# A change to a kernel

A Trainium2 kernel in raw Bass for eight cores. Each change is traced through the code before it is run; then its result is given, and at the end why.

## The inputs

From the reference program:

~~~python
D_MODEL = 2048
BATCH = 4
SEQ = 4096
DEPTH = 1
POOL_WIDTH = D_MODEL // 2
POOL_WINDOWS = (2, 4, 8, 16)
N_POOL_GROUPS = len(POOL_WINDOWS)
POOL_GROUP = POOL_WIDTH // N_POOL_GROUPS
CONV_WIDTH = D_MODEL // 2
CONV_KERNEL = 31
D_FF = ((8 * D_MODEL // 3 + 255) // 256) * 256
N_BRANCHES = 2
IN_WIDTH = POOL_WIDTH + 2 * CONV_WIDTH + N_BRANCHES * D_MODEL
FFN_RESIDUAL_WEIGHT = 0.5
EPS = 1e-6
kernel_name = "gated_pool_conformer_macaron_block"
def setup_inputs(seed: int = 0) -> dict:
    key = jax.random.key(seed)
    ks = jax.random.split(key, 24)
    f32 = jnp.float32
    def nrm(k, shape, fan_in, scale=1.0):
        return (jax.random.normal(k, shape, f32) * (scale * fan_in ** -0.5)).astype(f32)
    def gain(k, shape):
        return (1.0 + 0.02 * jax.random.normal(k, shape, f32)).astype(f32)
    L = DEPTH
    return {
        "x": jax.random.normal(ks[0], (BATCH, SEQ, D_MODEL), f32),
        "ffn1_norm": gain(ks[1], (L, D_MODEL)),
        "ffn1_w_in": nrm(ks[2], (L, D_MODEL, 2 * D_FF), D_MODEL),
        "ffn1_w_out": nrm(ks[3], (L, D_FF, D_MODEL), D_FF),
        "mix_norm": gain(ks[4], (L, D_MODEL)),
        "w_in": nrm(ks[5], (L, D_MODEL, IN_WIDTH), D_MODEL),
        "b_in": (0.02 * jax.random.normal(ks[6], (L, IN_WIDTH), f32)).astype(f32),
        "pool_w_grp": nrm(ks[7], (L, N_POOL_GROUPS, POOL_GROUP, POOL_GROUP), POOL_GROUP),
        "pool_scale": gain(ks[8], (L, POOL_WIDTH)),
        "pool_w_proj": nrm(ks[9], (L, POOL_WIDTH, D_MODEL), POOL_WIDTH),
        "conv_dw": nrm(ks[10], (L, CONV_KERNEL, CONV_WIDTH), CONV_KERNEL),
        "conv_b": (0.02 * jax.random.normal(ks[11], (L, CONV_WIDTH), f32)).astype(f32),
        "conv_ln_g": gain(ks[12], (L, CONV_WIDTH)),
        "conv_ln_b": (0.02 * jax.random.normal(ks[13], (L, CONV_WIDTH), f32)).astype(f32),
        "conv_w_proj": nrm(ks[14], (L, CONV_WIDTH, D_MODEL), CONV_WIDTH),
        "w_out": nrm(ks[15], (L, D_MODEL, D_MODEL), D_MODEL),
        "ffn2_norm": gain(ks[16], (L, D_MODEL)),
        "ffn2_w_in": nrm(ks[17], (L, D_MODEL, 2 * D_FF), D_MODEL),
        "ffn2_w_out": nrm(ks[18], (L, D_FF, D_MODEL), D_FF),
        "final_norm": gain(ks[19], (D_MODEL,)),
    }
~~~

## The kernel

This version passes the check below. Parts that the changes do not touch are left out, as marked.

~~~python
from collections import deque
from contextlib import ExitStack
import numpy as np
import concourse.bass as bass
import concourse.mybir as mybir
from concourse.bass_utils import run_bass_kernel_spmd
F32 = mybir.dt.float32
BF16 = mybir.dt.bfloat16
F16 = mybir.dt.float16
AF = mybir.ActivationFunctionType
ALU = mybir.AluOpType
D = 2048
DFF = 5632
NKD = D // 128
# ... lines 15 to 18 left out
TB = 1024
TA = TB + HALO
# ... lines 21 to 24 left out
KCONV = 31
INW = POOLW + 2 * CONVW + 2 * D
EPS = 1e-6
NBANK = 8
NRAW = 3
PE, ACT, DVE, POOL, SP = "tensor", "scalar", "vector", "gpsimd", "sync"
# ... lines 31 to 34 left out
C_NF = C_N3 + NKD
# ... lines 36 to 40 left out
C_CVK = C_LNB + 8
C_EPS = C_CVK + 8 * KCONV
# ... lines 43 to 47 left out
XB0 = 0
YB0 = 59136
CV0 = 116480
SM0 = 124800
TL0 = 132992
BIGB = 172544
class Buf:
    __slots__ = ("name", "w", "r", "alias")
    def __init__(self, name):
        self.name = name
        self.w = None
        self.r = []
        self.alias = ()
class Prog:
    def __init__(self, nc, stack):
        self.nc = nc
        self.stack = stack
        self.q = {e: [] for e in ENGS}
        self.sems = {}
        self.cnt = {}
        self.seen = {e: {} for e in ENGS}
        for e in ENGS:
            self.newsem(e)
    def newsem(self, key):
        self.sems[key] = self.stack.enter_context(self.nc.semaphore("s_" + str(key)))
        self.cnt[key] = 0
        return key
    def _deps(self, eng, reads, writes):
        need = {}
        def add(tok):
# ... lines 78 to 102 left out
    def op(self, eng, fn, reads=(), writes=(), semkey=None, incval=1):
        waits = self._deps(eng, reads, writes)
        key = semkey if semkey is not None else eng
# ... lines 106 to 108 left out
        sem = sems[key]
        def emit(e, waits=waits, fn=fn, sem=sem, incval=incval):
            for k, v in waits:
                e.wait_ge(sems[k], v)
            fn(e).then_inc(sem, incval)
# ... lines 114 to 120 left out
    def wait_for(self, eng, bufs):
        waits = self._deps(eng, bufs, ())
        sems = self.sems
        def emit(e, waits=waits):
            for k, v in waits:
                e.wait_ge(sems[k], v)
        self.q[eng].append(emit)
    def emit_all(self):
        with self.nc.Block() as block:
            for ename in ENGS:
                lst = self.q[ename]
# ... lines 132 to 137 left out
class Unit:
    __slots__ = ("ap", "bufs")
    def __init__(self, ap, bufs):
        self.ap, self.bufs = ap, bufs
class Weights:
    def __init__(self, P, raw, dr, plan, staged):
        self.P, self.raw, self.dr = P, raw, dr
        self.plan = plan
        self.staged = staged
        self.asked = []
        self.units = []
        self.pos = 0
        self.ends = []
        self.freed = 0
        self.gate = None
        self.half = [Buf(f"raw{i}") for i in range(2 * NRAW)]
        self.semk = {e: [P.newsem(f"raw{e}{i}") for i in range(2 * NRAW)] for e in (POOL, SP)}
    def fits(self, key):
        size = 2 if key[0].startswith("ffn") or key[0] == "w_in" else 1
        lo = self.pos + (self.pos % size)
        old = self.ends[self.freed - 1] if self.freed else 0
        return lo + size - old <= 2 * NRAW, lo, size
    def send(self, key):
        name, idx = key
        _, lo, size = self.fits(key)
# ... lines 163 to 167 left out
        dst = self.raw[:, 2048 * h:2048 * h + n]
        bufs = self.half[h:h + size]
        if name in self.staged:
            assert self.staged[name][idx].w is not None
            self.P.op(SP, lambda e: e.dma_start(out=dst, in_=src), reads=[self.staged[name][idx]], writes=bufs,
                      semkey=self.semk[SP][h], incval=16)
        else:
            if self.gate is not None and self.units:
                self.P.wait_for(POOL, self.gate)
                self.gate = None
            self.P.op(POOL, lambda e: e.dma_start(out=dst, in_=src), writes=bufs, semkey=self.semk[POOL][h],
# ... lines 179 to 185 left out
    def get(self, name, idx):
        n = len(self.asked)
        self.asked.append((name, idx))
        if self.plan is None:
            self.send((name, idx))
        else:
            assert self.plan[n] == (name, idx)
            self.pump()
            assert len(self.units) > n
        return self.units[n]
    def release(self, k=1):
        self.freed += k
        self.pump()
def emit_program(nc, st, dr, plan):
    P = Prog(nc, st)
    def sb(name, shape, dt):
        return st.enter_context(nc.sbuf_tensor(name, shape, dt))
    BIG = sb("BIG", [128, BIGB // 4], F32)
    CST = sb("CST", [128, NCST], F32)
    ONES = sb("ONES", [128, 128], F32)
    RS = [sb("RSA", [128, TA], F32), sb("RSB", [128, TB], F32)]
    LNT = sb("LNT", [128, TB], F32)
    UH = sb("UH", [128, 8, 16], F32)
    raw = sb("raw", [128, 4096 * NRAW], F16)
# ... lines 210 to 212 left out
    def region(name, lo, nbytes):
        assert lo + nbytes <= BIGB, name
        b = Buf(name)
        marks.append((lo, lo + nbytes, b))
        return b
    def view(lo, shape, dt):
        n = int(np.prod(shape))
        sz = 4 if dt is F32 else 2
        ap = BIG[:, lo // 4:(lo + n * sz) // 4]
        if dt is not F32:
            ap = ap.bitcast(dt)
        if len(shape) == 1:
            return ap
        if len(shape) == 2:
            return ap.rearrange("p (a b) -> p a b", b=shape[1])
        if len(shape) == 3:
            return ap.rearrange("p (a b c) -> p a b c", b=shape[1], c=shape[2])
        return ap.rearrange("p (a b c d) -> p a b c d", b=shape[1], c=shape[2], d=shape[3])
    class Half:
        pass
    HA, HB, HC = Half(), Half(), Half()
    HA.i, HA.T, HA.w, HA.np, HA.off = 0, TA, TA // 4, 2, HALO
    HB.i, HB.T, HB.w, HB.np, HB.off = 1, TB, TB // 2, 1, 0
    HC.i, HC.T, HC.w, HC.np, HC.off = 0, TB, TB // 2, 1, 0
    F11, F21, F22, FT4, FT1, FT2, FT3 = range(7)
    class Forms:
        def __init__(self, name, lo, w, np_):
            self.w, self.np = w, np_
            v = view(lo, (8, np_, 7 * w), BF16).rearrange("p k n (f w) -> p k n f w", w=w)
            self.v = [v[:, :, p] for p in range(np_)]
            self.b = [[[region(f"{name}{p}_{k}_{f}", lo + ((k * np_ + p) * 7 + f) * w * 2, w * 2)
                        for f in range(7)] for k in range(8)] for p in range(np_)]
        def rhs(self, f, k, p):
# ... lines 246 to 251 stand in the diff
    FX = Forms("FX", XB0, HB.w, 1)
    FY = Forms("FY", YB0, HB.w, 1)
    HMB = Forms("HMB", YB0, HB.w, 1)
    class Tile4:
        def __init__(self, name, lo, w):
            self.t = view(lo, (4, w), F32)
            self.b = [region(f"{name}q{i}", lo + i * w * 4, w * 4) for i in range(4)]
            self.w = w
            self.sem = P.newsem(name)
            self.sem2 = P.newsem(name + "g")
        def rows(self):
            return self.t.rearrange("p (m n) w -> p m (n w)", m=2)
    class Pair2:
        def __init__(self, tile, i):
            self.t, self.b = tile.t[:, 2 * i:2 * i + 2, :], tile.b[2 * i:2 * i + 2]
    UTA = [Tile4(f"uta{i}", lo, HA.w) for i, lo in
# ... lines 268 to 278 stand in the diff
            self.t = view(lo, (n,) if m == 1 else (m, n), dt)
            self.b = region(name, lo, m * n * sz)
            self.sem = P.newsem(name) if sem else None
            self.n = n
    ROWP = [Row(f"rowp{i}", TL0 + 12672 + 8192 * i, TB, F32, 2) for i in range(2)]
    ROWX = [Row(f"rowx{i}", lo, TB, F32, 2) for i, lo in enumerate((SM0 - 8192, XB0 + 50944))]
    STG = [Row(f"stg{i}", 162048 + 2048 * i, TB, BF16) for i in range(4)]
    STGB = [[Row(f"stgb{i}", lo, TB, BF16) for i, lo in
             enumerate([XB0 + 49152 + 2048 * i for i in range(4)] + [166144, 168192])],
            [Row(f"stgc{i}", YB0 + 32768 + 2048 * i, TB, BF16) for i in range(6)]]
    GAB = [Row(f"gab{i}", lo, TB, BF16) for i, lo in enumerate((TL0 + 24576, TL0 + 26624, 164096, 170240))]
    PLO = [Row(f"plo{i}", lo, TB, BF16) for i, lo in enumerate((162048, 166144, 168192))]
    SQB = Row("sqb", TL0 + 32768, TB, sem=False)
# ... lines 292 to 298 left out
    for S, mx in enumerate(MXS):
# ... lines 300 to 319 left out
        lo = (TL0, TL0 + 16384)[S]
        mx.TMP = [Row(f"tmp{S}{i}", lo + 2048 * i, 512, sem=False) for i in range(4)]
        lo = (XB0 + 49152, TL0 + 24576)[S]
        mx.MP = [Row(f"mp{S}{i}", lo + 4096 * i, TB, sem=False) for i in range(2)]
# ... lines 324 to 327 left out
    SQ = [Row(f"sq{i}", TL0 + i * 2112, 528, sem=False) for i in range(8)]
# ... lines 329 to 331 left out
    for a in range(n):
        lo, hi, _ = marks[order[a]]
        for c in range(a + 1, n):
            l2, h2, b2 = marks[order[c]]
            if l2 >= hi:
                break
            al[order[a]].append(b2)
            al[order[c]].append(marks[order[a]][2])
    for i in range(n):
        marks[i][2].alias = tuple(al[i])
    b_stage = {nm: [Buf(f"{nm}_{i}") for i in range(24)] for nm in ("ffn1_o16", "ffn2_o16")}
    W = Weights(P, raw, dr, plan, b_stage)
    to_stage = deque([("ffn1", c * 8 + m) for c in range(3) for m in range(8)]
                     + [("ffn2", i) for i in range(24)])
    s_st = [P.newsem(f"st{i}") for i in range(6)]
# ... lines 347 to 352 stand in the diff
    b_CST = Buf("CST")
    b_ONES = Buf("ONES")
    b_UH = [Buf(f"UH{j}") for j in range(8)]
    b_bank = [Buf(f"bank{i}") for i in range(NBANK)]
    s_c = P.newsem("cload")
    s_x0 = [P.newsem(f"x0{i}") for i in range(9)]
    b_D = {}
    for nm in ("x", "X1", "X2", "out"):
        b_D[nm] = [[[Buf(f"{nm}{h}_{j}_{p}") for p in range(2)] for j in range(NKD)] for h in range(2)]
    b_GD = [[Buf(f"gd{S}_{j}") for j in range(8)] for S in range(2)]
    b_CD = [[Buf(f"cd{S}_{j}") for j in range(8)] for S in range(2)]
    s_mx = [P.newsem(f"mx{q}") for q in range(8)]
# ... lines 365 to 368 left out
    state = {"bank": 0, "tmp": 0, "stg": 0, "pe": 0.0, "dve": 0.0, "t": 0, "mxr": 0, "go": 0, "set": 0, "bg": 0.0,
# ... lines 370 to 372 left out
    bg = deque()
    slow = deque()
    hot = deque()
    between = deque()
    timed = []
    held = set()
    pending = set()
    late = deque()
    late4 = deque()
    early = deque()
    def nbank(hold=False):
        i = state["bank"]
        while i in held:
            i = (i + 1) % NBANK
        state["bank"] = (i + 1) % NBANK
        if hold:
            held.add(i)
        return i
# ... lines 391 to 394 left out
    def cst(c):
        return CST[:, c:c + 1]
    def vec(cost, fn, reads, writes):
        state["dve"] = max(state["dve"], state["pe"] - 3.0) + cost
        P.op(DVE, fn, reads=reads, writes=writes)
    def vt(cost, out, in0, in1, op, reads, writes):
        vec(cost, lambda e: e.tensor_tensor(out=out, in0=in0, in1=in1, op=op), reads, writes)
    def vs(cost, out, in0, scalar, in1, op0, op1, reads, writes):
        vec(cost, lambda e: e.scalar_tensor_tensor(out=out, in0=in0, scalar=scalar, in1=in1, op0=op0, op1=op1),
            reads, writes)
    def c1(n):
        return n / 960.0 + 0.16
    def c2(n):
        return n / 1920.0 + 0.1
    def act(out, in_, func, reads, writes, **kw):
        P.op(ACT, lambda e: e.activation(out=out, in_=in_, func=func, **kw), reads=reads, writes=writes)
    def dma(out, in_, reads, writes, sem):
        P.op(SP, lambda e: e.dma_start(out=out, in_=in_), reads=reads, writes=writes, semkey=sem, incval=16)
# ... lines 413 to 424 left out
    def flush(q):
        while q or timed:
            while q:
                q.popleft()()
                drain(between)
            if timed:
                timed.pop(0)[1]()
    def drain(q):
        while q:
            q.popleft()()
# ... lines 435 to 457 left out
        P.op(PE, fn, reads=reads, writes=[b_bank[bank]])
        state["pe"] += len(pairs) * (w / 2400.0 + 0.0025)
    def bk(bank, w):
        return banks[bank][:, 0:w]
    def ones_sum(rhs, rbufs, bank, w, start, stop):
        P.op(PE, lambda e: e.matmul(bk(bank, w), ONES[:], rhs, start=start, stop=stop),
             reads=rbufs + [b_ONES], writes=[b_bank[bank]])
        state["pe"] += 4 * w / 2400.0
    def rstd(bank, h, t0, w):
        rs = RS[h][:, t0:t0 + w]
        act(rs, bk(bank, w), AF.Sqrt, [b_bank[bank], b_CST], [b_RS[h]], bias=cst(C_EPS))
        vec(w * 6 / 960.0, lambda e: e.reciprocal(out=rs, in_=rs), [b_RS[h]], [b_RS[h]])
    def some_stats(h, gs):
        bks = []
# ... lines 472 to 474 left out
        for (t0, w), bank in zip(gs, bks):
            rstd(bank, h, t0, w)
            held.discard(bank)
    def all_stats(h, T):
        some_stats(h, groups(T))
    def groups(T):
        return [(i * (T // 4), T // 4) for i in range(4)] if T == TA else [(0, 512), (512, 512)]
    def stats_later(h, T, us, then=None):
        pending.add(h)
        def fin():
            all_stats(h, T)
            pending.discard(h)
            if then is not None:
                then()
# ... lines 489 to 508 stand in the diff
            self.n = 0
# ... lines 510 to 515 stand in the diff
                self.slot[n] = W.get(name, idx)
        def nxt(self, part):
            n = self.n + 1
            if n == self.stop:
                return
            if n >= len(self.lst):
                if self.follow is not None:
                    self.follow.sums(0, part)
                return
            self.sums(n, part)
        def sums(self, n, part):
            if part == 0:
                for m in range(n):
                    self.fetch(m)
                while len(self.lst[n]) == 2:
                    self.fetch(n)
                    n += 1
                self.fetch(n)
# ... lines 534 to 540 stand in the diff
        def plain(self):
            n = self.n
            self.fetch(n)
            self.n += 1
            return self.slot[n]
        def run(self, forms, jobs, first=False, hook=None):
# ... lines 547 to 562 stand in the diff
        bases = [0, 4] if np_ == 2 else [4 * state["set"]]
        if np_ == 1:
            state["set"] ^= 1
        for base in bases:
            if hook is None or base == bases[0]:
                held.update(range(base, base + 4))
# ... lines 569 to 575 stand in the diff
            base = bases[p]
            G, Z, K, V = range(base, base + 4)
            job = jobs[p]
            start = step < 2
            if first and start and (p == 0 or hook is None):
                part(p, step, range(nk - 1, nk), False, True)
            else:
                part(p, step, range(nk), start, True)
            run = (lambda fn: fn()) if wait is None else wait.append
            if step == 0:
# ... lines 586 to 592 stand in the diff
                act(bk(Z, w), bk(V, w), AF.Copy, [b_bank[V]], [b_bank[Z]])
# ... lines 594 to 600 stand in the diff
                    else:
                        lows.append(job.lower)
                if p == np_ - 1:
# ... lines 604 to 621 stand in the diff
            part(p, 1, range(nk - 1), True, False)
        if hook is not None:
            for p in range(np_):
                held.update(range(bases[p], bases[p] + 4))
                if first and p == 0:
                    firsts(p)
                wait = []
                for step in range(7):
                    do(step, p, wait)
                hook(p)
                for fn in wait:
                    fn()
                held.difference_update(range(bases[p], bases[p] + 4))
        else:
# ... lines 636 to 641 left out
            for base in bases:
                held.difference_update(range(base, base + 4))
    def make_forms(forms, k, p):
        v, b = forms.v[p], forms.b[p][k]
        w = forms.w
        vt(c2(2 * w), v[:, k, FT1::2, :], v[:, k, FT3:F21:-4, :], v[:, k, F11::6, :], ALU.subtract,
           [b[FT3], b[F22], b[F11]], [b[FT1], b[FT3]])
        vt(c2(w), v[:, k, FT2, :], v[:, k, F22, :], v[:, k, FT1, :], ALU.subtract, [b[F22], b[FT1]], [b[FT2]])
        vt(c2(w), v[:, k, FT4, :], v[:, k, F21, :], v[:, k, FT2, :], ALU.subtract, [b[F21], b[FT2]], [b[FT4]])
    def top(forms, k, p):
        return forms.v[p][:, k, F11::6, :], [forms.b[p][k][F11], forms.b[p][k][FT3]]
# ... lines 653 to 662 stand in the diff
    def scale2(out, ob, in_, ib, h, p, w):
        vt(c1(2 * w), out, in_, rs2(h, p, w), ALU.mult, ib + [b_RS[h]], ob)
    class Ffn:
        def __init__(self, nm, h, hf, hid, src, dst, un=False):
            win, self.h, self.hf, self.hid, self.un = nm + "_w_in", h, hf, hid, un
            self.src, self.dst = src, dst
            A = h is HA
            if A:
                self.gt = [[UTA[4], UTA[5]], [UTA[6], UTA[7]]]
                self.up = [[Pair2(UTA[p], i) for p in range(2)] for i in range(2)]
            else:
                self.gt = [[UTB[2]], [UTB[3]]]
                self.up = [[Pair2(UTB[0], i)] for i in range(2)]
            lst = []
# ... lines 677 to 684 left out
        def chunk_in(self, c, lo=0, hi=None, hook=None, arm=False):
# ... lines 686 to 689 left out
            for i in range(lo, CHUNKS[c] if hi is None else hi):
                tg, tu = self.gt[self.i % 2], self.up[self.i % 2]
                self.i += 1
                def gate(p):
                    t, b = tg[p].t, tg[p].b
                    def upper(ps, pb):
                        if un:
                            scale2(t[:, 0:2, :], b[0:2], ps, pb, h.i, p, w)
                            late.append(lambda: act(t, t, AF.Silu, b, b))
                            late.append(lambda: late4.append(lambda: vt(c1(4 * w), tg[p].rows(), tg[p].rows(),
                                                    RS[h.i][:, p * 2 * w:(p + 1) * 2 * w].unsqueeze(1)
                                                    .to_broadcast([128, 2, 2 * w]), ALU.mult, b + [b_RS[h.i]], b)))
                        else:
                            act(t[:, 0:2, :], ps, AF.Silu, pb, b[0:2])
                            late.append(lambda: act(t[:, 2:4, :], t[:, 2:4, :], AF.Silu, b[2:4], b[2:4]))
                    def lower():
                        scale2(t[:, 2:4, :], b[2:4], t[:, 2:4, :], b[2:4], h.i, p, w)
                    return Job(t, b, lower if un else None, upper)
                def up(p):
                    u, g = tu[p], tg[p]
                    def lower():
                        while late4:
                            late4.popleft()()
                        out, ob = bottom(self.hid, i, p)
                        vs(c1(2 * w), out, u.t, 0.5, g.t[:, 2:4, :], ALU.mult, ALU.mult, u.b + g.b[2:4], ob)
                    def upper(ps, pb):
                        out, ob = top(self.hid, i, p)
                        vs(c1(2 * w), out, ps, 0.5, g.t[:, 0:2, :], ALU.mult, ALU.mult, pb + g.b[0:2], ob)
                        make_forms(self.hid, i, p)
# ... lines 719 to 726 left out
            drain(late)
            drain(late4)
        def xrows(self, nm, m, p):
            h = self.h
            d = dr[nm + "AB"[h.i]].rearrange("q (a m) t -> q a m t", a=2)
            return d[:, :, m, p * 2 * h.w:(p + 1) * 2 * h.w], [b_D[nm][h.i][m + 8 * a][p] for a in range(2)]
        def chunk_out(self, c, un=None, homes=None, stats=True, add=False):
            h = self.h
            w, np_ = h.w, h.np
            full = c == len(CHUNKS) - 1 and stats
            first = c == 0 and self.src != self.dst
            ut = UTA if h is HA else UTB
            grp = [ut[i:i + np_] for i in range(0, len(ut) - np_ + 1, np_)]
            if homes is not None:
                cts, xts = [[t] for t in homes], grp[1:4]
            elif full and h is HA:
                cts, xts = grp[0:3], grp[3:5]
            elif full:
                cts, xts = grp[0:3], grp[3:4]
            elif first or add:
                cts, xts = grp[0:2], grp[2:4]
            else:
                cts, xts = grp[2:4] + grp[0:2], []
            nm_in = self.src if first else self.dst
            def load_x(m):
                for p in range(np_):
                    t = xts[m % len(xts)][p]
                    ap, db = self.xrows(nm_in, m, p)
                    dma(t.rows(), ap, db, t.b, t.sem)
            def put(m, p, t):
                ap, db = self.xrows(self.dst, m, p)
                if xts:
                    dma(ap, t.rows(), t.b, db, t.sem)
                else:
                    P.op(POOL, lambda e: e.dma_start(out=ap, in_=t.rows(), accum_op=ALU.add),
                         reads=t.b, writes=db, semkey=t.sem2, incval=16)
            def job(m, p):
# ... lines 764 to 766 left out
                def lower():
                    vt(c1(2 * w), t.t[:, 2:4, :], t.t[:, 2:4, :], x.t[:, 2:4, :], ALU.add, b[2:4] + x.b[2:4], b[2:4])
                def upper(ps, pb):
# ... lines 770 to 789 left out
            def gain(p, m, t):
                F = (HMA, HMB)[h.i]
# ... lines 792 to 795 left out
            def square(p, a, m, t, x):
                rows = t.rows()[:, a, :]
                bt = t.b[2 * a:2 * a + 2]
                if len(xts) == 1:
                    xr, bx = SQB.t, [SQB.b]
                else:
                    xr, bx = x.rows()[:, a, :], x.b[2 * a:2 * a + 2]
                act(xr, rows, AF.Square, bt, bx)
                rs = RS[h.i][:, p * 2 * w:(p + 1) * 2 * w]
                if m == 0 and a == 0:
                    vec(c2(2 * w), lambda e: e.tensor_copy(out=rs, in_=xr), bx, [b_RS[h.i]])
                else:
                    vt(c1(2 * w), rs, rs, xr, ALU.add, bx + [b_RS[h.i]], [b_RS[h.i]])
            for m in range(len(xts)):
                load_x(m)
            lasts = [[], []]
            for m in range(8):
                self.u.run(self.hid, [job(m, p) for p in range(np_)], m == 0)
            drain(late)
            drain(late4)
            for fn in lasts[0]:
                fn()
# ... lines 818 to 823 stand in the diff
            vs(c1(2 * w), out, rows[a].rearrange("p (n w) -> p n w", w=w), cst(cg + k + 8 * a), rs2(h, p, w),
               ALU.mult, ALU.mult, rbufs + [b_RS[h], b_CST], ob)
        make_forms(forms, k, p)
    def gain_forms(forms, k, p, rows, rbufs, cg):
        w = forms.w
        for (out, ob), a in ((top(forms, k, p), 0), (bottom(forms, k, p), 1)):
            act(out, rows[a].rearrange("p (n w) -> p n w", w=w), AF.Copy, rbufs + [b_CST], ob, scale=cst(cg + k + 8 * a))
        make_forms(forms, k, p)
    def pair_rows(nm, h, k):
        return dr[nm + "AB"[h]].rearrange("q (a m) t -> q a m t", a=2)[:, :, k, :]
    def pair_load(nm, h, k, r):
        dma(r.t, pair_rows(nm, h, k), [b_D[nm][h][k + 8 * a][p] for a in range(2) for p in range(2)], [r.b], r.sem)
    def prep_stats(nm, h):
# ... lines 837 to 839 left out
        def add(k, a):
            r = ROWP[k % 2]
            rs, x = RS[h][:, 0:TB], r.t[:, a, :]
# ... lines 843 to 869 left out
    def prep_forms(nm, h, cg, forms, pace=0.0, tiles=None, ks=range(8), last=6.0):
# ... lines 871 to 877 left out
        for n in range(-1, N):
            def step(n=n):
# ... lines 880 to 889 left out
    LNV = ((CG.t[:, 0:TB], CG.b, CG.sem), (CC.t, CC.b, CC.sem))
    def conv_bg(S):
        cur = {}
        def load(j):
# ... lines 894 to 896 left out
            bufs = [b_GD[0][j]] + ([b_GD[1][j]] if S else [])
            if S == 0:
                dma(t.t, dr["GD0"][j], bufs, [t.b], t.sem)
            else:
                dma(t.t[:, 0:HALO], dr["GD0"][j][:, TB:TA], bufs, [t.b], t.sem)
                dma(t.t[:, HALO:HALO + TB], dr["GD1"][j], bufs, [t.b], t.sem)
# ... lines 903 to 922 left out
        def done(j):
            dma(dr["CD"][S, j], CC.t, [CC.b], [b_CD[S][j]], CC.sem)
# ... lines 925 to 936 left out
        def square_add(c, cb, sq, sb_):
            mu, q = RS[S][:, 0:TB], LNT[:]
            def add(acc, ab, src, b):
# ... lines 940 to 944 left out
            def first():
# ... lines 946 to 956 left out
        def again(n=0):
            if n < len(missed):
                t, b, sem = LNV[n % 2]
                dma(t, dr["CD"][S, missed[n]], [b_CD[S][missed[n]]], [b], sem)
                slow.appendleft(lambda: again(n + 1))
            if n:
                t, b, _ = LNV[(n - 1) % 2]
                for fn in square_add(t, b, t, b)[::-1]:
                    slow.appendleft(fn)
            else:
                idle(8.0)
# ... lines 968 to 993 left out
    def ln_bg(S):
        tiles = LNV if S else [(r.t, r.b, r.sem) for r in LNX]
        todo = slow if S else bg
        mu, q = RS[S][:, 0:TB], LNT[:]
        def load(j):
            t, b, sem = tiles[j % 2]
            dma(t, dr["CD"][S, j], [b_CD[S][j]], [b], sem)
        def use(j):
            t, b, _ = tiles[j % 2]
            vt(c1(TB), t, t, mu, ALU.subtract, [b, b_RS[S]], [b])
            vt(c1(TB), t, t, q, ALU.mult, [b, b_LNT], [b])
        def put(j):
            t, b, _ = tiles[j % 2]
# ... lines 1007 to 1027 left out
    def proj(ws, m, h, hb, t0, w, nk=NKD, kw=128):
        bank = nbank()
# ... lines 1030 to 1033 left out
        lst = [("w_in", j, 8) for j in range(8)]
# ... lines 1035 to 1038 left out
    def mix_a(S, U, ready, hook):
        mx = MXS[S]
        F, h = (HMA, HMB)[S], (HA, HB)[S]
        w, np_ = h.w, h.np
        T = h.T
# ... lines 1044 to 1046 left out
        lo = 0 if S == 0 else HALO
# ... lines 1048 to 1050 left out
            def job(p):
                t = head.popleft() if head else rot("t", tiles)
                r = t.rows()
                def lower():
                    scale2(t.t[:, 2:4, :], t.b[2:4], t.t[:, 2:4, :], t.b[2:4], S, p, w)
                    if fin_lower is not None:
                        early.append(lambda: fin_lower(p, r[:, 1, :], t.b[2:4]))
                def upper(ps, pb):
                    scale2(t.t[:, 0:2, :], t.b[0:2], ps, pb, S, p, w)
                    early.append(lambda: fin_upper(p, r[:, 0, :], t.b[0:2]))
                    if both is not None:
                        early.append(lambda: both(p, r, t.b))
                return Job(t.t, t.b, lower, upper)
            return [job(p) for p in range(np_)]
        for j in range(8):
# ... lines 1066 to 1068 left out
            def both(p, r, b, j=j, go=go):
                a, z = span(p)
                def fin():
                    vs(c1(2 * w), go.t[:, lo + a:lo + z], r[:, 1, :], cst(C_BIN + 8 + j), r[:, 0, :], ALU.add, ALU.mult,
                       b + [b_CST], [go.b])
                    if p == np_ - 1:
                        dma(dr[f"GD{S}"][j], go.t[:, lo:lo + T], [go.b], [b_GD[S][j]], go.sem)
# ... lines 1076 to 1102 left out
        def u_unit(b):
            drain(hot)
# ... lines 1105 to 1122 left out
        def gates(i, col, nm, bufs):
            st = [rot("stg", STG) for _ in range(2)]
            def put(m):
                j, s = 2 * i + m, st[m]
                def fn(p, r, rb):
# ... lines 1128 to 1131 left out
                    if p == np_ - 1:
                        dma(dr[nm][S, j], s.t, [s.b], [bufs[S][j]], s.sem)
                return fn
            U.run(F, pair(put(0), put(1)))
        def grp(gi):
            drain(hot)
# ... lines 1138 to 1142 left out
            for m in range(2):
# ... lines 1144 to 1149 left out
                dma(dr["MXD"][S][:, j, :], mr.t, [mr.b], [b_MXD[S][j]], mr.sem)
# ... lines 1151 to 1161 left out
        drain(early)
# ... lines 1163 to 1167 left out
    def staged(t, nm, S, bufs, j):
        src = dr[nm][S, j] if nm != "MD" else dr[nm][j]
        dma(t.t, src, [bufs[j]], [t.b], t.sem)
        return t
    def pool_proj(S):
        mx = MXS[S]
        live = {j: staged(GAB[j % 4], "GA", S, b_GA[S], j) for j in range(3)}
        for cb in range(8):
            ws = W.get("pool_w_proj", cb)
            for m in range(2):
# ... lines 1178 to 1188 left out
                dma(dr["MD"][j], o.t, [o.b], [b_MD[j]], o.sem)
            W.release()
    def mix_b(S, with_pool, then=None):
# ... lines 1192 to 1199 left out
        for cb in range(8):
            wp = W.get("pool_w_proj", cb) if with_pool else None
            ws = W.get("conv_w_proj", cb)
            for m in range(2):
# ... lines 1204 to 1207 left out
                for s in range(2):
                    sl = slice(s * 512, (s + 1) * 512)
                    if with_pool:
                        bank = proj(wp, m, mx.MX, mx.b_MX, s * 512, 512, 8, 256)
# ... lines 1212 to 1217 left out
                    bank = proj(ws, m, mx.CN, mx.b_CN, s * 512, 512, 8, 256)
# ... lines 1219 to 1225 left out
        def load(j):
            t = mx.MR[j % len(mx.MR)]
            dma(t.t, x1[:, j, off:off + TB], b_D["X1"][S][j], [t.b], t.sem)
            return t
        rows = {j: load(j) for j in range(2)}
        for j in range(NKD):
            ws = W.get("w_out", j)
# ... lines 1233 to 1235 left out
            bks = [nbank(True) for _ in range(2)]
# ... lines 1237 to 1248 left out
            dma(dr["X2" + "AB"[S]][:, j, :], r.t, [r.b], b_D["X2"][S][j], r.sem)
            rs = RS[S][:, 0:TB]
# ... lines 1251 to 1256 left out
    class _V:
        def __init__(self, r):
            self.t, self.b, self.sem = r.t[:, 0:TB], r.b, r.sem
    MR2 = [_V(CG), _V(CC)]
    def final_bg(h):
        x2, rs = dr["X2" + "AB"[h]], RS[h][:, 0:TB]
        def load(k):
            r = MR2[k % 2]
            dma(r.t, x2[:, k, :], b_D["X2"][h][k], [r.b], r.sem)
        def square(k):
            r = MR2[k % 2]
            act(r.t, r.t, AF.Square, [r.b], [r.b])
# ... lines 1269 to 1274 left out
        def norm(k):
            r = MR2[k % 2]
            vs(c1(TB), r.t, r.t, cst(C_NF + k), rs, ALU.mult, ALU.mult, [r.b, b_RS[h], b_CST], [r.b])
            dma(dr["out" + "AB"[h]][:, k, :], r.t, [r.b], b_D["out"][h][k], r.sem)
# ... lines 1279 to 1305 left out
    PIECES = ((0, 4), (8, 12), (4, 8), (12, 16))
    xp = [(p, lo, hi) for p in range(2) for lo, hi in PIECES]
    xp[7:] = [(1, 12, 15), (1, 15, 16)]
    for i, (p, lo, hi) in enumerate(xp):
        dma(view(x0_at[p][lo], (hi - lo, 528), F32), dr["xA"][:, lo:hi, p * 528:(p + 1) * 528], [], b_X0[p][lo:hi],
            s_x0[i])
    W.gate = b_X0[1]
    F = Ffn("ffn1", HA, HFA, HIA, "x", "X1", un=True)
    F.u.begin()
    for B in (2, 3, 6, 7):
        P.op(PE, lambda e, B=B: e.matmul(bk(B, 264), ONES[:], CST[:, 0:264], start=True, stop=True),
             reads=[b_ONES, b_CST], writes=[b_bank[B]])
# ... lines 1318 to 1325 left out
    def x_tiles(i):
        lo, hi = PIECES[i]
        return [(k, SQ[4 * (i % 2) + k - lo]) for k in range(lo, hi)]
    def x_prep(p, i):
        lo, hi = PIECES[i]
# ... lines 1331 to 1366 left out
        F.chunk_in(c, hook=x_stats if c == 0 else None)
# ... lines 1368 to 1370 left out
        F.chunk_out(c, un=C_N2)
    prep_stats("x", 1)
    FB = Ffn("ffn1", HB, FY, FX, "x", "X1")
# ... lines 1374 to 1378 left out
    F = FB
    for c in range(3):
        state["ffn"] = c < 2
        F.chunk_in(c, arm=c == 0)
# ... lines 1383 to 1385 left out
        F.chunk_out(c, un=C_N2)
# ... lines 1387 to 1399 left out
    F = Ffn("ffn2", HC, FX, FY, "X2", "X2")
    F.u.begin()
    for c in range(2):
        F.u.stop = (21 if c == 0 else 43) + 1 if c else None
        F.chunk_in(c)
        F.chunk_out(c, add=c == 1)
    F.u.stop = None
    need_cn(1)
    mix_b(1, False)
    stats_later(1, TB, 30.0)
    F.u.begin()
    F.chunk_in(2)
    run_timed(1)
    prep_forms("X2", 1, C_N3, FX, 5.0, [ROWX[(0, 1, 0, 1, 0, 1, 0, 0)[k]] for k in range(8)])
    FB = Ffn("ffn2", HB, FX, FY, "X2", "X2")
    F.u.follow = FB.u
    F.chunk_out(2, stats=False, add=True)
    flush(bg)
    final_bg(0)
# ... lines 1419 to 1436 stand in the diff
SHAPES = {
    "ffn1_w_in": (44, 4096), "ffn2_w_in": (44, 4096), "w_in": (28, 4096), "w_out": (16, 2048),
    "pool_w_grp": (4, 512), "pool_w_proj": (8, 2048), "conv_w_proj": (8, 2048),
}
def build_nc(plan):
    nc = bass.Bass("TRN2", target_bir_lowering=False)
    dr = {}
    def din(name, shape):
        dr[name] = nc.dram_tensor(name, list(shape), F32, kind="ExternalInput").ap()
    def dint(name, shape, dt=F32):
        dr[name] = nc.dram_tensor(name, list(shape), dt, kind="Internal").ap()
# ... lines 1448 to 1454 left out
        for c, np_ in enumerate(CHUNKS):
            din(f"{nm}{c}", (8, 128, 4 * np_ * 128))
            parts += [dr[f"{nm}{c}"][m] for m in range(8)]
        dr[nm] = parts
        dr[nm[0:4] + "_o16"] = []
        for c, np_ in enumerate(CHUNKS):
# ... lines 1461 to 1473 left out
    for h in "AB":
        dr["out" + h] = nc.dram_tensor("out" + h, [128, NKD, TB], F32, kind="ExternalOutput").ap()
# ... lines 1476 to 1501 left out
def quads(w, kpairs, mpairs):
    K, M = w.shape
# ... lines 1504 to 1518 left out
        for c, np_ in enumerate(CHUNKS):
# ... lines 1520 to 1528 left out
    for lo, n in ((0, 4), (24, 8), (40, 8)):
# ... lines 1530 to 1557 left out
def kernel(**inputs):
    if "nc" not in _NC_CACHE:
        _, plan = build_nc(None)
# ... lines 1561 to 1569 left out
~~~

## The check

Each version is built for the chip and then run in the instruction-level simulator with its race detector on. The run must end, and the outputs must be finite and agree with the reference within bounds. A version can fail by a data race, a semaphore race, a deadlock, NaN or inf, wrong values, a read of memory that it has not written, or a refusal by the build. The simulator fills memory that was never written with NaN and refuses most reads of bytes that still belong to an earlier tile. The race detector takes semaphore waits and drains, with what follows from them, as order. Queue order serves between TensorE's matmuls and transposes, except in the row-tile case below; on another engine it does not order a compute instruction's write after an earlier compute instruction's read, whatever the distance. It also counts as data races, when nothing orders them, two engines on one PSUM bank and 32-partition quadrant, reads included; two matmuls from different row tiles of one tiling mode into one bank and quadrant; and two Pool instructions in which different Q7 cores both read or both write the same 16 partitions, the cores being counted from each operand's start partition. A wait on an engine's compute instruction covers its earlier compute instructions. Most reads of SBUF or PSUM bytes last written under another tensor's name are refused, padding included.

## Change 1, to the kernel above

~~~diff
--- before.py
+++ after.py
@@ -246,6 +246,13 @@
             return self.v[p][:, k, f, :]
         def buf(self, f, k, p):
             return self.b[p][k][f]
+    class Cols:
+        def __init__(self, forms, lo, hi):
+            self.f, self.lo, self.hi, self.w = forms, lo, hi, hi - lo
+        def rhs(self, f, k, p):
+            return self.f.v[p][:, k, f, self.lo:self.hi]
+        def buf(self, f, k, p):
+            return self.f.b[p][k][f]
     HFA = Forms("HFA", XA0, HA.w, 2)
     HIA = Forms("HIA", YA0, HA.w, 2)
     HMA = Forms("HMA", XA0, HA.w, 2)
@@ -268,11 +275,16 @@
            enumerate([TL0 + 4224 * i for i in range(8)] + [YA0 + 59136, TL0 + 33792])]
     UTB = [Tile4(f"utb{i}", TL0 + 8192 * i, HB.w) for i in range(4)]
     XTX = [Tile4(f"xtx{i}", XB0 + i * 8192, HB.w) for i in range(7)]
+    CUT = 256
+    b_HO = [[[region(f"ho{i}_{q}_{s}", lo + q * 2048 + s * CUT * 4, (512 - CUT if s else CUT) * 4) for s in range(2)]
+             for q in range(4)] for i, lo in enumerate([XB0 + 8192 * i for i in range(7)] + [TL0])]
     class Sums:
-        def __init__(self, name, lo):
-            self.v = view(lo, (4, 1024), F16)
-            self.b = [region(f"{name}{q}", lo + 2048 * q, 2048) for q in range(4)]
-    SM = Sums("sm", SM0)
+        def __init__(self, v, b):
+            self.v, self.b = v, b
+    def sums_at(name, lo):
+        v = view(lo, (4, 1024), F16)
+        return Sums([v[:, q, :] for q in range(4)], [region(f"{name}{q}", lo + 2048 * q, 2048) for q in range(4)])
+    SM, SM2 = sums_at("sm", SM0), sums_at("sn", CV0)
     class Row:
         def __init__(self, name, lo, n, dt=F32, m=1, sem=True):
             sz = 4 if dt is F32 else 2
@@ -347,6 +359,10 @@
     b_st = [Buf(f"st{i}") for i in range(6)]
     b_RS = [Buf("RSA"), Buf("RSB")]
     b_LNT = Buf("LNT")
+    SM3 = Sums([t[:, 512 * i:512 * (i + 1)].bitcast(F16) for t in (RS[0], LNT) for i in range(2)],
+               [b for b in (b_RS[0], b_LNT) for i in range(2)])
+    b_OUT = [[[Buf(f"o{m}_{a}_{s}") for s in range(2)] for a in range(2)] for m in range(8)]
+    s_out = [P.newsem(f"out{i}") for i in range(4)]
     for i in range(2):
         MXS[1].CN.append(RS[0][:, 512 * i:512 * (i + 1)].bitcast(BF16))
         MXS[1].b_CN.append(b_RS[0])
@@ -489,20 +505,20 @@
         later(us, fin)
     PRODUCTS = ((("raw", 0), F11, 0), (("sum", 2), FT3, 1), (("sum", 1), FT2, 0), (("raw", 1), F21, 2),
                 (("sum", 0), FT1, 3), (("raw", 3), FT4, 0), (("sum", 3), F22, 3))
-    def make_sums(ws, nk, part):
+    def make_sums(ws, nk, part, sm):
         L = nk * 128
         q = ws.ap.rearrange("p (q l) -> p q l", q=4)
         rb = ws.bufs
-        s = SM.v[:, :, 0:L]
-        b = SM.b
+        s = [v[:, 0:L] for v in sm.v]
+        b = sm.b
         if part == 0:
-            vt(c2(L), s[:, 2, :], q[:, 0, :], q[:, 2, :], ALU.subtract, rb, [b[2]])
+            vt(c2(L), s[2], q[:, 0, :], q[:, 2, :], ALU.subtract, rb, [b[2]])
         elif part == 1:
-            vt(c2(L), s[:, 0, :], q[:, 2, :], q[:, 3, :], ALU.add, rb, [b[0]])
+            vt(c2(L), s[0], q[:, 2, :], q[:, 3, :], ALU.add, rb, [b[0]])
         elif part == 2:
-            vt(c2(L), s[:, 1, :], s[:, 0, :], q[:, 0, :], ALU.subtract, rb + [b[0]], [b[1]])
+            vt(c2(L), s[1], s[0], q[:, 0, :], ALU.subtract, rb + [b[0]], [b[1]])
         else:
-            vt(c2(L), s[:, 3, :], q[:, 1, :], s[:, 1, :], ALU.subtract, rb + [b[1]], [b[3]])
+            vt(c2(L), s[3], q[:, 1, :], s[1], ALU.subtract, rb + [b[1]], [b[3]])
     class Units:
         def __init__(self, lst):
             self.lst = lst
@@ -510,6 +526,7 @@
             self.slot = {}
             self.stop = None
             self.follow = None
+            self.alt = {}
         def fetch(self, n):
             if n not in self.slot:
                 name, idx = self.lst[n][:2]
@@ -534,7 +551,7 @@
             else:
                 while len(self.lst[n]) == 2:
                     n += 1
-            make_sums(self.slot[n], self.lst[n][2], part)
+            make_sums(self.slot[n], self.lst[n][2], part, self.alt.get(n, SM))
         def begin(self):
             for part in range(3):
                 self.sums(self.n, part)
@@ -547,16 +564,20 @@
             n = self.n
             nk = self.lst[n][2]
             ws = self.slot[n]
-            wino(ws, nk, forms, jobs, self.nxt, first, hook)
+            wino(ws, nk, forms, jobs, self.alt.get(n, SM), self.nxt, first, hook)
             self.n += 1
+            if n not in self.alt:
+                W.release()
+            drain(between)
+        def again(self, n, forms, jobs, mid):
+            wino(self.slot[n], self.lst[n][2], forms, jobs, self.alt[n], None, False, None, mid)
             W.release()
-            drain(between)
         def arm(self, forms):
             ws = self.slot[self.n]
             k = 0
             for B in (2, 3, 6, 7):
                 mms(B, forms.w, [(ws.ap[:, 0:128], forms.rhs(F11, k, 0))], ws.bufs + [forms.buf(F11, k, 0)], True, True)
-    def wino(ws, nk, forms, jobs, nxt, first, hook):
+    def wino(ws, nk, forms, jobs, sm, nxt, first, hook, mid=None):
         w = forms.w
         raw4 = ws.ap.rearrange("p (q l) -> p q l", q=4)
         np_ = len(jobs)
@@ -569,7 +590,7 @@
         lows = deque()
         def part(p, step, ks, start, stop):
             (kind, a), f, bi = PRODUCTS[step]
-            A, rb = (raw4[:, a, :], ws.bufs) if kind == "raw" else (SM.v[:, a, :], [SM.b[a]])
+            A, rb = (raw4[:, a, :], ws.bufs) if kind == "raw" else (sm.v[a], [sm.b[a]])
             mms(bases[p] + bi, w, [(A[:, k * 128:(k + 1) * 128], forms.rhs(f, k, p)) for k in ks],
                 rb + [forms.buf(f, k, p) for k in ks], start, stop)
         def do(step, p, wait=None):
@@ -586,7 +607,7 @@
                 act(bk(K, w), bk(G, w), AF.Copy, [b_bank[G]], [b_bank[K]])
             elif step == 1:
                 drain(early)
-                act(job.t7, bk(Z, w), AF.Copy, [b_bank[Z]], [job.b7])
+                act(job.t7, bk(Z, w), AF.Copy, [b_bank[Z]], job.b7)
             elif step == 2:
                 act(bk(V, w), bk(G, w), AF.Copy, [b_bank[G]], [b_bank[V]])
             elif step == 4:
@@ -594,7 +615,7 @@
             elif step == 5:
                 drain(late)
                 vt(c1(2 * w), job.low, PSUM[:, G:G + 2, 0:w], job.t7.unsqueeze(1).to_broadcast([128, 2, w]), ALU.add,
-                   [b_bank[G], b_bank[Z], job.b7], job.blow)
+                   [b_bank[G], b_bank[Z]] + job.b7, job.blow)
                 if job.lower is not None:
                     if np_ == 1 or wait is not None:
                         run(lambda: job.lower())
@@ -604,18 +625,22 @@
                     drain(lows)
             elif step == 6:
                 run(lambda: job.upper(PSUM[:, K:K + 2, 0:w], [b_bank[K], b_bank[V]]))
-            if p == 0 and step == 0:
-                make_sums(ws, nk, 3)
-            if p == np_ - 1:
+            if p == 0 and step == 0 and nxt is not None:
+                make_sums(ws, nk, 3, sm)
+            if p == np_ - 1 and nxt is None and step == 2:
+                drain(late)
+            elif p == np_ - 1 and nxt is not None:
                 if step == 2:
                     drain(late)
                     nxt(0)
                 elif step == 4:
                     nxt(1)
                     nxt(2)
+            if mid is not None and step == 3:
+                mid()
             if 1 <= step <= 4 and late4:
                 late4.popleft()()
-            if np_ == 1 or step < 4:
+            if np_ == 1 and nxt is not None or step < 4:
                 run_bg()
         def firsts(p):
             part(p, 0, range(nk - 1), True, False)
@@ -653,10 +678,10 @@
     def bottom(forms, k, p):
         return forms.v[p][:, k, F21:F22 + 1, :], forms.b[p][k][F21:F22 + 1]
     class Job:
-        def __init__(self, t, b, lower, upper):
-            n = len(b)
-            self.t7, self.b7 = t[:, n - 1, :], b[n - 1]
-            self.low, self.blow = t[:, n - 2:n, :], b[n - 2:n]
+        def __init__(self, t, b, lower, upper, b7=None):
+            n = t.shape[1]
+            self.t7, self.b7 = t[:, n - 1, :], b7 or [b[n - 1]]
+            self.low, self.blow = t[:, n - 2:n, :], b[len(b) // n * (n - 2):]
             self.lower, self.upper = lower, upper
     def rs2(h, p, w):
         return RS[h][:, p * 2 * w:(p + 1) * 2 * w].rearrange("p (n w) -> p n w", w=w)
@@ -818,6 +843,81 @@
             late4.extend(lasts[1])
             if un is None:
                 drain(late4)
+        def chunk_last(self, c, homes, xts):
+            cut = CUT
+            h, w, u = self.h, self.h.w, self.u
+            rs = RS[h.i][:, 0:TB].rearrange("p (n w) -> p n w", w=w)
+            n0 = u.n + 5
+            u.alt = {n0: SM, n0 + 1: SM2, n0 + 2: SM3}
+            def load_x(m):
+                t = xts[m % 3]
+                ap, db = self.xrows(self.dst, m, 0)
+                dma(t.rows(), ap, db, t.b, t.sem)
+            def job(m, lo, hi):
+                t, x = homes[m], xts[m % 3]
+                n = 2 * (hi - lo)
+                ps = ([0] if lo == 0 else []) + ([1] if hi == w else [])
+                def hb(a):
+                    return [b_HO[m][q][i] for q in (2 * a, 2 * a + 1) for i in ps]
+                def pick(v, a):
+                    return v.t[:, 2 * a:2 * a + 2, lo:hi]
+                def lower():
+                    vt(c1(n), pick(t, 1), pick(t, 1), pick(x, 1), ALU.add, hb(1) + x.b[2:4], hb(1))
+                def square(a):
+                    bx = x.b[2 * a:2 * a + 2]
+                    act(pick(x, a), pick(t, a), AF.Square, hb(a), bx)
+                    r = rs[:, :, lo:hi]
+                    if m == 0 and a == 0:
+                        vec(c2(n), lambda e: e.tensor_copy(out=r, in_=pick(x, a)), bx, [b_RS[h.i]])
+                    else:
+                        vt(c1(n), r, r, pick(x, a), ALU.add, bx + [b_RS[h.i]], [b_RS[h.i]])
+                    if a == 1 and m + 3 < 8:
+                        load_x(m + 3)
+                def upper(ps, pb):
+                    vt(c1(n), pick(t, 0), ps, pick(x, 0), ALU.add, pb + x.b[0:2], hb(0))
+                    late4.extend([lambda: square(0), lambda: square(1)])
+                return Job(t.t[:, :, lo:hi], hb(0) + hb(1), lower, upper, [b_HO[m][3][i] for i in ps])
+            def stats(lo, hi):
+                if state["bank"] % 4 < 2:
+                    state["bank"] = 4 * state["set"] + 2
+                bks = [nbank(True) for _ in range(2)]
+                for i in range(2):
+                    ones_sum(rs[:, i, lo:hi], [b_RS[h.i]], bks[i], hi - lo, True, True)
+                for i in range(2):
+                    act(rs[:, i, lo:hi], bk(bks[i], hi - lo), AF.Sqrt, [b_bank[bks[i]], b_CST], [b_RS[h.i]], bias=cst(C_EPS))
+                vec((hi - lo) * 12 / 960.0, lambda e: e.reciprocal(out=rs[:, :, lo:hi], in_=rs[:, :, lo:hi]),
+                    [b_RS[h.i]], [b_RS[h.i]])
+                held.difference_update(bks)
+            def norm(m, a, lo, hi):
+                t = homes[m]
+                v, k = t.t[:, 2 * a:2 * a + 2, lo:hi], m + 8 * a
+                bt = [b_HO[m][q][lo > 0] for q in (2 * a, 2 * a + 1)]
+                vs(c1(2 * (hi - lo)), v, v, cst(C_NF + k), rs[:, :, lo:hi], ALU.mult, ALU.mult,
+                   bt + [b_RS[h.i], b_CST], bt)
+                o = dr["out" + "AB"[h.i]][:, k, :].rearrange("p (n w) -> p n w", w=w)[:, :, lo:hi]
+                dma(o, v, bt, [b_OUT[m][a][lo > 0]], s_out[m % 4])
+            for m in range(3):
+                load_x(m)
+            for m in range(5):
+                u.run(self.hid, [job(m, 0, w)], m == 0)
+            for m in range(5, 8):
+                u.run(Cols(self.hid, 0, cut), [job(m, 0, cut)])
+            drain(late)
+            drain(late4)
+            def early_norm():
+                stats(0, cut)
+                for j in range(8):
+                    for a in range(2):
+                        bg.append(lambda j=j, a=a: norm(j, a, 0, cut))
+            for m in range(5, 8):
+                u.again(n0 + m - 5, Cols(self.hid, cut, w), [job(m, cut, w)], early_norm if m == 5 else None)
+            drain(late)
+            drain(late4)
+            stats(cut, w)
+            flush(bg)
+            for m in range(8):
+                for a in range(2):
+                    norm(m, a, cut, w)
     def norm_forms(forms, k, p, rows, rbufs, cg, h):
         w = forms.w
         for (out, ob), a in ((top(forms, k, p), 0), (bottom(forms, k, p), 1)):
@@ -1419,18 +1519,11 @@
     F = FB
     for c in range(3):
         F.chunk_in(c)
-        homes = XTX + [UTB[0]] if c == 2 else None
-        F.chunk_out(c, homes=homes, add=True)
+        if c < 2:
+            F.chunk_out(c, add=True)
     flush(bg)
-    all_stats(1, TB)
-    for m in range(8):
-        for a in range(2):
-            t = homes[m]
-            rows, bt = t.rows()[:, a, :], t.b[2 * a:2 * a + 2]
-            k = m + 8 * a
-            vs(c1(TB), rows, rows, cst(C_NF + k), RS[1][:, 0:TB], ALU.mult, ALU.mult, bt + [b_RS[1], b_CST], bt)
-            dma(dr["outB"][:, k, :], rows, bt, b_D["out"][1][k], t.sem)
-    P.wait_for(SP, [b for h in b_D["out"] for row in h for b in row])
+    F.chunk_last(2, XTX + [UTB[0]], UTB[1:4])
+    P.wait_for(SP, [b for row in b_D["out"][0] for b in row] + [b for r in b_OUT for a in r for b in a])
     if plan is not None:
         P.emit_all()
     return W.asked
~~~

### Trace

1. The diff, hunk by hunk.
   - `Cols`: a column slice of a `Forms`.
   - `b_HO`: regions of 1024 bytes each over the eight homes. `Sums` becomes lists, with `SM` at `SM0` and `SM2` at `CV0`.
   - `SM3`: lies in `RS[0]` and `LNT`. New bookkeeping `b_OUT` and four semaphores `s_out`.
   - `make_sums`: takes `sm`.
   - `Units`: gains `alt` and `again`; `run` skips the release for `alt` units.
   - `wino`: takes `sm` and `mid`, and accepts `nxt=None`. `b7` becomes a list.
   - `Job`: counts by `t.shape[1]`.
   - `chunk_last`: new. The tail of the program calls it and waits on `b_OUT`.

2. Space for the sums. `SM2` covers 116480 to 124672, and `SM0` is 124800, so it ends 128 bytes short. `CV0` to `SM0` is 8320 bytes, and `CG` and `CC` are used by `final_bg(0)` through `MR2`. Could SM2 overwrite live rows? `region(...)` puts SM2 into `marks` before the alias loop, and `flush(bg)` empties the final pass before `chunk_last`. The first SM2 write then carries alias dependencies. Closed by `marks[i][2].alias = tuple(al[i])`.

3. `SM3`. Each `t[:, 512 * i:512 * (i + 1)].bitcast(F16)` holds 1024 f16 values. The last chunk's sums need `L = nk * 128`. `din(f"{nm}{c}", (8, 128, 4 * np_ * 128))` and the raw unit width of 4096 bound `nk` by 8, so L is at most 1024. Views run RS0, RS0, LNT, LNT, and the buffers run `b_RS[0]`, `b_RS[0]`, `b_LNT`, `b_LNT`, which match. RS[0] last serves `final_bg(0)`, which is flushed; `chunk_last` uses `RS[h.i]` with h.i = 1. No RS[0] or LNT use falls between the sums and their second reading.

4. Unit numbers. The in units are 44 (`ffn2_w_in` has 44 rows) and the out units 24, so 68 in all. At `chunk_last`, `u.n` is 60 and `n0` is 65. Runs 60 to 64 use SM and release. Run 64 builds parts 0 to 2 of unit 65 in SM; run 65 builds part 3 at step 0 and fills SM2 for 66; run 66 fills SM3 for 67; run 67 finds `n >= len(self.lst)` with `follow` None and returns. Is SM overwritten before `again(65)`? No: every later sum goes to SM2 or SM3, and `again` passes `nxt=None`, which skips `make_sums`.

5. Raw slots. The ring has `2 * NRAW` = 6 halves and each ffn unit takes two. When 67 is fetched in run 66, units up to 64 are freed, and 65, 66, 67 occupy exactly 6. `lo + size - old <= 2 * NRAW` holds with equality, since `lo` is even and all units in this stretch have size 2. `assert len(self.units) > n` therefore holds. `again` releases 65, 66, 67 in order, so `self.ends[self.freed - 1]` stays right. No wait can be on a later op: each op depends on earlier emitted ones, so a cycle would need a circular emission order, which does not exist.

6. `Job` shapes. Full width: `t.shape[1]` is 4 and `b` has 8 entries, `hb(0)` then `hb(1)`, so `blow` = `b[4:]` = `hb(1)`. Half width: 4 entries, `b[2:]` = `hb(1)`. For `Pair2`, n = 2 and `b[0:]` is as before. `b7` covers quarter 3 in every half used. `hb` takes the outer list `ps`; the parameter `ps` in `upper` shadows it only there, and `hb` keeps the list. The `b7` users, the ACT copy and the `job.low` add, are both converted to lists.

7. Residual tiles. Loads 0, 1, 2 go to UTB[1], UTB[2], UTB[3]. `square(1)` of m = 0 to 4 issues loads 3 to 7. `upper` of m queues two squares in `late4`, popped at steps 1 and 2 of run m+1, so load m+3 is emitted before run m+3. For m = 5, 6, 7 no further load follows. Tiles 2, 0, 1 keep x for columns 256 to 511, because the first-half squares write only `pick(x, a)` at 0:256. `again` then reads unchanged values. Closed by `if a == 1 and m + 3 < 8`.

8. Sum of squares. m = 0, a = 0 copies all 512 by 2 columns; the others add. Columns 0:256 are complete after run 67 and the two drains. `early_norm` is called at step 3 of `again(65)`, so `stats(0, cut)` sees all 16 rows. Later squares touch only `rs[:, :, 256:512]`. The whole of RS[1] is one Buf, so DVE, ACT and PE are ordered. `stats(cut, w)` comes after the last drain. In that function ACT writes slice 0 after both PE reads are recorded on `b_RS`, which is safe.

9. Banks in `stats` inside `mid`. Running `wino` holds its four banks, and `state["set"]` already names the other set. `nbank(True)` skips held banks; with a start of 2 or 6 it takes two banks of the other set. If `state["bank"]` is 3 or 7, the skipping gives 3 then 0, or 7 then 4, still outside the held set. The previous `upper` on DVE reads K and V there; PE's write carries `b_bank`. The Skill's rule that two engines must not meet in one bank × quadrant is kept by those dependencies. `ones_sum` with `start=True` clears bits in its own bank only, which matches the Trainium skill's PSUM page on zero regions, so the open Winograd groups survive.

10. Does the half-width matmul fit? `mms(bases[p] + bi, w, ...)` gets `Cols.w` = 256, `rhs` slices 256 columns, and `PSUM[:, G:G + 2, 0:w]` reads the same 256. The second pass starts groups afresh (`start = step < 2`), as in the full pass. Operands are SBUF or PSUM, with at most one PSUM tensor input per DVE op.

11. Norm and output. `norm` takes `b_HO[m][q][lo > 0]` for quarters 2a and 2a+1. While `again` writes half 1 of home 5, norm writes half 0, so the bytes are disjoint. Output rows use k = m + 8a, and time is n·512 + column on both sides. Homes XTX lie over FX, whose last readers are in `chunk_in(2)`; `b_HO` regions alias FX and UTB[0].

12. `s_out` is shared by eight DMAs each (two m, two a, two halves), several in flight. Could a wait be met by the wrong increments? The Trainium skill's DMA page warns about sharing one semaphore in flight. An intermediate wait would need a later op on `b_HO[m]` half 0 or on `b_OUT`; none is emitted. The only wait is the final `P.wait_for(SP, ...)`, whose highest value per semaphore is 8 × 16 = 128, the full total. The inside of `_deps` is left out, but 128 can only be met by all. Half A still waits through `b_D["out"][0]`.

13. Order of DRAM reads: `load_x` reads X2 under `b_D["X2"][1][m + 8a][0]`, written by the puts of chunk 1. `FB` has `src` = `dst` = X2, and `add=True` wrote through the same buffers, so the read waits.

14. Weighing. No fault appeared in slots, sums, banks or buffers. The riskiest access is the shared `s_out` semaphores, closed by the single total wait; next is the reuse of SM2 and SM3 across the second pass, closed by `nxt=None`. What remains open is only in left-out lines, such as other users of `SM` or `b7`. The forecast is a pass.

Verdict before the run: it passes the check (chance of passing: 86 in 100).

### Result

The version passed the check. It also gave the right result on a Trainium2 chip.

## Why change 1 passed

A near version failed with a semaphore race:

~~~text
SemaphoreRace: DVE (I-43497) waits for semaphore $234 s_out0 >= 16, which can be met by SP (I-46739) (incremented it to 16) and also by SP (I-46757) (incremented it to 64): on hardware the wait may pass after either.
~~~

From that version to this one (the hunks that bear on the fault; 11 others are left out):

~~~diff
--- before.py
+++ after.py
@@ -276,4 +276,7 @@
     UTB = [Tile4(f"utb{i}", TL0 + 8192 * i, HB.w) for i in range(4)]
     XTX = [Tile4(f"xtx{i}", XB0 + i * 8192, HB.w) for i in range(7)]
+    CUT = 256
+    b_HO = [[[region(f"ho{i}_{q}_{s}", lo + q * 2048 + s * CUT * 4, (512 - CUT if s else CUT) * 4) for s in range(2)]
+             for q in range(4)] for i, lo in enumerate([XB0 + 8192 * i for i in range(7)] + [TL0])]
     class Sums:
         def __init__(self, v, b):
@@ -883,5 +891,6 @@
             def norm(m, a, lo, hi):
                 t = homes[m]
-                v, bt, k = t.t[:, 2 * a:2 * a + 2, lo:hi], t.b[2 * a:2 * a + 2], m + 8 * a
+                v, k = t.t[:, 2 * a:2 * a + 2, lo:hi], m + 8 * a
+                bt = [b_HO[m][q][lo > 0] for q in (2 * a, 2 * a + 1)]
                 vs(c1(2 * (hi - lo)), v, v, cst(C_NF + k), rs[:, :, lo:hi], ALU.mult, ALU.mult,
                    bt + [b_RS[h.i], b_CST], bt)
~~~

The riskiest place is `s_out`: `dma(o, v, bt, [b_OUT[m][a][lo > 0]], s_out[m % 4])` puts homes m and m + 4 on one semaphore, with several DMAs in flight. It stays right because no instruction waits for an intermediate count.

`bt = [b_HO[m][q][lo > 0] for q in (2 * a, 2 * a + 1)]` gives each column half its own Buf. The second-half `norm` therefore does not depend on the first half's output DMA. The only printed wait on these counts is the final `P.wait_for(SP, ...)` over all `b_OUT`: 8 increments of 16, or 128 per semaphore.

The near version used `t.b[2 * a:2 * a + 2]` for both halves. On `s_out0` the first-half DMAs of homes 0 and 4 count to 16, 32, 48 and 64. A DVE write to home 0's second half then waited for 16, although its columns were disjoint from those being read. The message names increments to 16 and to 64. The likely waiter is `norm(0, 0, cut, w)`, and the likely incrementers are the DMAs of `norm(0, 0, 0, cut)` and `norm(4, 1, 0, cut)`.

The deciding rule is the DMA page's: two DMAs in flight on one semaphore can fill each other's count. The message applies it.

The trace in hindsight. The forecast was right. Step 12 decided it: eight DMAs per semaphore and one total wait of 128. It covers the near version's fault, with step 11 supplying the disjoint halves.

Step 9 is incomplete at "If `state["bank"]` is 3 or 7, the skipping gives 3 then 0, or 7 then 4": the first holds only with banks 4 to 7 held and the second only with 0 to 3 held. With banks 0 to 3 held and a start of 3 it gives 4 then 5, and with 4 to 7 held a start of 7 gives 0 then 1. These are still outside the held set.

Step 12 rested partly on the left-out `_deps`; the pass settles that doubt for this program in the simulator. The correct chip run is one result.

To carry over. When a tile is split so that parts are stored by DMAs sharing a semaphore, check that dependency tracking is split the same way, so that no later write to a disjoint part waits on an intermediate count while an increment that the wait does not count is ordered neither after the wait nor after the increments it counts.
